# A change to a kernel

A Trainium2 kernel in raw Bass. Each change is traced through the code before it is run; then its result is given, and at the end why.

## The inputs

From the reference program:

~~~python
D_MODEL = 1024
BATCH = 1
SEQ = 512
DEPTH = 2
CHUNK = 64
Q_BLOCK = 128
EPS = 1e-6
NEG_INF = -1e30
MLA_HEADS = 8
QK_NOPE = 64
QK_ROPE = 32
V_HEAD = 64
Q_LORA = 256
KV_LORA = 128
ROPE_THETA = 10000.0
MLA_WIDTH = MLA_HEADS * V_HEAD
POOL_WINDOWS = (2, 4, 8, 16)
POOL_GROUPS = 4
POOL_GROUP_DIM = 64
POOL_WIDTH = POOL_GROUPS * POOL_GROUP_DIM
POOL_MAX_WIN = 16
SGU_BLOCK = 128
SGU_GROUPS = 4
SGU_GROUP_DIM = 64
SGU_WIDTH = SGU_GROUPS * SGU_GROUP_DIM
CONV_K = 3
CONV_WIDTH = 256
N_BRANCH = 4
D_FF = ((8 * D_MODEL + 3 * 256 - 1) // (3 * 256)) * 256
IN_SIZES = (Q_LORA, KV_LORA, QK_ROPE, POOL_WIDTH, SGU_WIDTH, SGU_WIDTH,
            CONV_WIDTH, CONV_WIDTH, CONV_WIDTH, N_BRANCH * D_MODEL)
IN_WIDTH = sum(IN_SIZES)
DEPTH_2 = 1
GRID_W = 64
CTX_LEN = 256
NA_HEADS = 8
NA_HEAD_DIM = 64
NA_WIN_ROWS = 8
NA_WIN_COLS = 16
GLA_HEADS = 4
GLA_DK = 64
GLA_DV = 128
GLA_GATE_RANK = 16
GLA_GATE_TAU = 16.0
GLA_LOG_ALPHA_MIN = -1.0
GLA_CHUNK = 64
N_MOD = 6
def setup_inputs(seed=0):
    out = dict(first_inputs(seed))
    for name, value in second_inputs(seed + 1).items():
        if name != "x":
            out[name + "_2"] = value
    return out
def setup_inputs(seed=0):
    import zlib
    import numpy as np
    out = dict(_drawn_inputs(seed))
    spreads = {}
    factors = {'g_cq': 7.263,
     'g_ckv': 4.575,
     'ctx_2': 5.787,
     'c_ctx_2': 3.493,
     'b_mod_2': 6.276,
     'norm1_g_2': 8.0,
     'norm2_g_2': 8.0,
     'na_q_norm_g_2': 8.0,
     'na_k_norm_g_2': 8.0,
     'na_rpb_2': 8.0,
     'gla_w_alpha_2': 6.223,
     'gla_b_alpha_2': 4.224,
     'gla_norm_g_2': 8.0,
     'w_branch_na_2': 2.981}
    for name, (base, spread) in spreads.items():
        noise = np.random.default_rng([zlib.crc32(name.encode()), seed]).standard_normal(out[name].shape)
        drawn = base * np.exp(spread * noise) if base else spread * noise
        out[name] = __import__('jax').numpy.asarray(drawn.astype(out[name].dtype))
    for name, factor in factors.items():
        out[name] = (out[name] * factor).astype(out[name].dtype)
    return out
~~~

## The kernel

This version passes the check below. Parts that the changes do not touch are left out, as marked.

~~~python
import numpy as np
import concourse.bass as bass
from concourse import mybir
from contextlib import ExitStack
F32 = mybir.dt.float32
F32R = mybir.dt.float32r
ALU = mybir.AluOpType
ACT = mybir.ActivationFunctionType
AXX = mybir.AxisListType.X
P, S, D, KT, TT = 128, 512, 1024, 8, 4
DEPTH, HEADS, FT, CTX = 2, 8, 22, 256
EPS = 1e-6
SCALE_MLA = (64 + 32) ** -0.5
BL = 140
B_CQ, B_KR, B_PIN, B_SU, B_SV, B_CVC, B_CVX, B_CVB = 0, (3, 5), (4, 6), 7, 9, 11, 13, 16
B_UQN, B_UQR, B_UKV, B_HEAD, B_BRA, B_OUT, B_FFN, B_DOWN = 15, 18, 19, 20, 52, 64, 72, 116
# ... lines 17 to 19 left out
USES = [("early", tuple(EARLY_BANK.count(b) for b in range(8))), ("head", (16, 16, 16, 4, 0, 0, 0, 0)),
        ("bra", (4, 4, 4, 4, 0, 0, 0, 0)), ("out", (2, 2, 2, 2, 0, 0, 0, 0)), ("ffn", (11, 11, 11, 11, 0, 0, 0, 0)),
        ("down", (2, 2, 2, 2, 0, 0, 0, 0))]
FIRST_USE, _t = {}, [0] * 8
for _name, _n in USES:
    FIRST_USE[_name] = tuple(_t)
    _t = [a + b for a, b in zip(_t, _n)]
# ... lines 27 to 33 stand in the diff
B2_NA, B2_BRA, B2_OUT, B2_FFN = B2 + N_EARLY, B2 + N_EARLY + 12, B2 + N_EARLY + 24, B2 + N_EARLY + 32
EARLY_2 = [(n, None) for n in ("lr_c", "kgc0", "zc0", "zc1", "zc2", "zc3")]
EARLY_2 += [("lr", 0), ("kg0", 1)] + [(n, None) for n in ("z0", "z1", "z2", "z3", "ks0")]
EARLY_2 += [("kg1", 2), ("kgc1", 2), ("ks1", None)]
EARLY_2 += [(f"vg{j}", 6) for j in range(6)]
# ... lines 39 to 47 left out
IN_TILES = [[(f"att{2 * p + h}_{d}", None) for d in range(2) for h in range(2)] for p in range(2)]
# ... lines 49 to 55 left out
_nth = [n for n, _ in EARLY_2 if n != "kss1"]
# ... lines 57 to 81 left out
C_IDENT, C_ONES, C_ROPE, C_INV, C_WIN, C_EPS, C_MASKQ, C_MASKK, N_CONST = 0, 128, 256, 768, 800, 802, 803, 931, 1059
class Count:
    def __init__(self, sem):
        self.sem, self.base, self.n, self.outer = sem, 0, 0, []
# ... lines 86 to 97 left out
def build(nc, io):
    NB = io["weights"].shape[0]
    ctx = ExitStack()
    with ctx:
# ... lines 102 to 110 left out
        resid = keep("resid", [P, KT, S])
        act_hi_at, act_lo_at = top[0], top[0] + KT * S * 4
        act_hi, act_lo = keep("act_hi", [P, KT, S], F32R), keep("act_lo", [P, KT, S], F32R)
        w_raw = keep("w_raw", [P, 2, 1024])
        w_hi, w_lo = keep("w_hi", [P, 2, 1024], F32R), keep("w_lo", [P, 2, 1024], F32R)
        tmp = keep("tmp", [P, 4, S])
        params_at = top[0]
        params = keep("params", [P, N_PARAM])
        const = keep("const", [P, N_CONST])
        spread = keep("spread", [P, 8, P])
        root, rroot = keep("root", [P, 8]), keep("rroot", [P, 8])
# ... lines 122 to 126 left out
        cs = keep("cs", [P, 2, 8])
        g_pre = keep("g_pre", [P, 8])
        pick = keep("pick", [P, 8])
# ... lines 130 to 154 left out
        early, _ = region(mix_end[0])
# ... lines 156 to 174 left out
        merge, _ = region(mrg_at)
        mrg_hi, mrg_lo = at("mrg_hi", [P, KT, S], phase + 16384, F32R), merge("mrg_lo", [P, KT, S], F32R)
        raw_hi, raw_lo = at("raw_hi", [P, KT, S], phase, F32R), at("raw_lo", [P, KT, S], phase + KT * S * 4, F32R)
# ... lines 178 to 181 left out
        mod_acc = at("mod_acc", [P, 32, P], act_lo_at)
        high, _ = region(rows_pos[0] + 2 * FT * S * 4)
# ... lines 184 to 188 left out
        y_root, y_rroot = spread[:, 0, :], spread[:, 1, :]
# ... lines 190 to 193 left out
        rstd_row, root_row = squares
# ... lines 195 to 216 left out
        bias = lay("bias", [P, 4, TT, 256], 40)
# ... lines 218 to 233 left out
        swap = const[:, C_ROPE:C_ROPE + P]
        ident, ones = const[:, C_IDENT:C_IDENT + P], const[:, C_ONES:C_ONES + P]
        rope = const[:, C_ROPE:C_ROPE + S]
        inv16 = const[:, C_INV:C_INV + 32].rearrange("p (c t) -> p c t", c=2)
        eps = const[:, C_EPS:C_EPS + 1]
# ... lines 239 to 243 left out
        bank = [ctx.enter_context(nc.psum_tensor(f"bank{i}", [P, 512], F32)) for i in range(8)]
        square_acc = bank[5][:, :]
        def sem(name):
            return ctx.enter_context(nc.semaphore(name))
        const_loaded, params_loaded = sem("const_loaded"), sem("params_loaded")
        x_loaded = [sem(f"x_loaded{k}") for k in range(KT)]
        raw_loaded = [sem("raw_loaded0"), sem("raw_loaded1")]
        hi_split, blocks_split, blocks_done = sem("hi_split"), sem("blocks_split"), sem("blocks_done")
        bank_free = [sem(f"bank_free{b}") for b in range(8)]
        x_ready = sem("x_ready")
        y_sq, y_sum, root_done, spread_done, bc_done = (sem(n) for n in (
            "y_sq", "y_sum", "root_done", "spread_done", "bc_done"))
        x_sq, x_summed, x_root = sem("x_sq"), sem("x_summed"), sem("x_root")
# ... lines 257 to 263 stand in the diff
            k_rope_ready = (sem(n) for n in (
                "pooled_ready", "sv_root", "vn_ready", "conv_ready", "small_done", "sgu_ready", "br_hi_ready",
                "br_lo_ready", "q_rope_ready", "k_rope_ready"))
        staged, scored, negmax_ready, prob_ready, prob_turned, prob_t_ready, pv_done, acc_ready = (sem(n) for n in (
            "staged", "scored", "negmax_ready", "prob_ready", "prob_turned", "prob_t_ready", "pv_done", "acc_ready"))
# ... lines 269 to 274 left out
        cs_loaded, cs_ready, mod_used, mods_done, mod_ready = (sem(n) for n in (
            "cs_loaded", "cs_ready", "mod_used", "mods_done", "mod_ready"))
        mod_loaded = [sem(f"mod_loaded{j}") for j in range(4)]
        g_pre_loaded, ident_placed = sem("g_pre_loaded"), sem("ident_placed")
# ... lines 279 to 309 left out
        block = ctx.enter_context(nc.Block())
        @block.sync
        def _(sp):
            weights = io["weights"]
            mods = io["mods"]
# ... lines 315 to 324 stand in the diff
                    for j in range(4):
                        load(BL * l + B_DOWN + 4 * i + j, j % 2)
                        n = 24 * l + 4 * i + j
                        sp.wait_ge(mod_used, n + 3)
                        sp.dma_start(mod_raw[:, j % 2, :], mods[n]).then_inc(mod_loaded[j], 16)
            sp.dma_start(swap, io["swap"]).then_inc(swap_loaded, 16)
            with sp.Fori(B2 // 2, NB // 2) as i:
# ... lines 332 to 336 left out
        def _(pool):
            def split(b, j):
                nc.gpsimd.tensor_tensor(w_hi[:, j, :], w_raw[:, j, :], one[:, 0:1].to_broadcast([P, 1024]), ALU.mult)\
                    .then_inc(hi_split, 1)
                pool.wait_ge(hi_split, b + 1)
                nc.gpsimd.tensor_tensor(w_lo[:, j, :], w_raw[:, j, :], w_hi[:, j, :].bitcast(F32),
# ... lines 343 to 352 stand in the diff
                        pool.wait_ge(raw_loaded[j], 16 * i + 16)
                        pool.wait_ge(blocks_done, 2 * i + j - 1)
                        split(2 * i + j, j)
            def add_scaled_rows(n):
                for k in range(KT):
                    pool.wait_ge(row_scaled, 8 * n + k + 1)
                    nc.gpsimd.tensor_tensor(resid[:, k, :], resid[:, k, :], tmp[:, k % 4, :], ALU.add)\
                        .then_inc(x_ready, 1)
# ... lines 361 to 366 left out
            for b in range(NB // 2 * 2, NB):
                pool.wait_ge(raw_loaded[b % 2], 16 * (b // 2 + 1))
                pool.wait_ge(blocks_done, b - 1)
                split(b, b % 2)
        @block.tensor
        def _(pe):
# ... lines 373 to 382 left out
            def take(b):
                pe.wait_ge(blocks_split, b + 3)
            def free(b, n):
                pe.wait_ge(bank_free[b], n + 1)
            def strip_sums(out, rows, start=True, stop=True):
                for g in range(TT):
                    last = mm(out[32 * g:32 * g + 32, :], ones[:, 0:32], rows[:, g * P:g * P + P], start=start, stop=stop)
                return last
            def strip_rows(out, strips):
                for g in range(TT):
                    last = mm(out[:, g * P:g * P + P], ident[:, 32 * g:32 * g + 1].to_broadcast([P, P]), strips,
                              start=True, stop=True)
                return last
# ... lines 396 to 398 left out
            def y_norm_last(n):
                pe.wait_ge(y_sq, 8 * n + 8)
                strip_sums(bank[7][:, 0:P], squares[1], start=False).then_inc(y_sum, 1)
# ... lines 402 to 404 left out
            def y_norm_spread(n):
                pe.wait_ge(spread_done, n + 1)
                strip_rows(bank[6], y_rroot).then_inc(bc_done, 1)
            def x_norm_sum(n, k):
                pe.wait_ge(x_sq, 8 * n + k + 1 - KT + len(SQUARED_BY_ACT))
                mm(bank[7][:, :], ones, squares[k % 2], start=(k == 0), stop=(k == KT - 1)).then_inc(x_summed, 1)
            def x_norm_added(n):
                pe.wait_ge(x_summed, 8 * n + KT - 1 + 2)
                strip_sums(bank[7][:, 0:P], sum_sq, stop=False)
            def x_norm_rest(n):
                pe.wait_ge(x_sq, 8 * n + len(SQUARED_BY_ACT))
                strip_sums(bank[7][:, 0:P], squares[(KT - 1) % 2], start=False).then_inc(x_summed, 1)
            def x_norm_total(n):
                pe.wait_ge(x_summed, 8 * n + KT - 1 + 2)
                mm(bank[7][:, :], ones, row_squares[:, KT - 2, :], start=True, stop=True).then_inc(x_summed, 1)
# ... lines 420 to 424 left out
            def high_parts(out, slot, tile, rows_hi, rows_lo, start):
                mm(out, w_hi[:, slot, tile * P:tile * P + P], rows_hi, start=start, stop=False)
                mm(out, w_hi[:, slot, tile * P:tile * P + P], rows_lo, start=False, stop=False)
            def low_part(out, slot, tile, rows_hi, stop):
                return mm(out, w_lo[:, slot, tile * P:tile * P + P], rows_hi, start=False, stop=stop)
            def block_product(b, out, slot, rows_hi, rows_lo, ks, start=True, stop=True, norm=None, each=None,
                              amid=None):
                pe.wait_ge(hi_split, b + 1)
                for t, k in enumerate(ks):
                    high_parts(out, slot, t, rows_hi[:, k, :], rows_lo[:, k, :], start and t == 0)
                    if each is not None:
                        each(k)
                if norm is not None:
                    y_norm_first(norm)
                if amid is not None:
                    amid()
                take(b)
                for t, k in enumerate(ks):
                    last = low_part(out, slot, t, rows_hi[:, k, :], stop and k == ks[-1])
# ... lines 444 to 460 stand in the diff
                    pe.wait_ge(hi_split, b + 1)
                    for k in range(KT):
                        mm(out, w_hi[:, slot, k * P:k * P + P], act_hi[:, k, :], start=(k == 0), stop=False)
                    for k in range(4):
                        mm(out, w_hi[:, slot, k * P:k * P + P], act_lo[:, k, :], start=False, stop=False)
                else:
                    for k in range(4, KT):
                        mm(out, w_hi[:, slot, k * P:k * P + P], act_lo[:, k, :], start=False, stop=False)
                    take(b)
                    for k in range(KT):
                        last = low_part(out, slot, k, act_hi[:, k, :], k == KT - 1)
                    last.then_inc(blocks_done, 1)
            def first_two(b, outs, lo0, slot, signal=True):
                take(b)
                take(b + 1)
# ... lines 476 to 491 left out
            def first_from_raw(b0, odd):
                for j in range(2):
                    b, slot, ks = b0 + j, (j + odd) % 2, range(KT - 1 if j == 0 else KT)
                    pe.wait_ge(hi_split, b + 1)
                    for k in ks:
                        pe.wait_ge(raw_lo_ready, 8 * DEPTH + k + 1)
                        high_parts(bank[j][:, :], slot, k, raw_hi[:, k, :], raw_lo[:, k, :], k == 0)
                        if j == 1 and k == 4:
                            pe.wait_ge(x_rroot, 1)
                            strip_rows(bank[7], y_rroot).then_inc(x_strips, 1)
# ... lines 502 to 505 left out
                    if j == 0:
                        x_norm_added(2 * DEPTH + 1)
                        x_norm_rest(2 * DEPTH + 1)
                        pe.wait_ge(raw_lo_ready, 8 * DEPTH + KT)
                        last = product(bank[j][:, :], slot, KT - 1, raw_hi[:, KT - 1, :], raw_lo[:, KT - 1, :], False, True)
                    last.then_inc(blocks_done, 1)
            def second_two(b0, lo0, odd):
                take(b0)
                for k in range(KT + 2):
# ... lines 515 to 519 left out
                    if k == 2:
                        pe.wait_ge(hi_split, b0 + 2)
# ... lines 522 to 576 left out
            def merging(l, b_bra, which, at, odd=0):
                at_hi, at_lo, _, _, _, _, heads_from = at
# ... lines 579 to 592 left out
            def w_out(l, b_out, which, at, odd=0, norm=None):
                _, _, _, _, m_hi, m_lo, _ = at
# ... lines 595 to 605 left out
            def take_bank(name):
                free(BANK_OF[name], USE_OF[name])
# ... lines 608 to 610 left out
            def mod_sums(half, b):
                for g in range(4):
                    last = mm(bank[b][32 * g:32 * g + 32, :], ones[:, 0:32],
                              mod_acc[:, 16 * half:16 * half + 16, 32 * g:32 * g + 32], start=True, stop=True)
                return last
            def context_sums(t):
                if t in (2, 4):
                    pe.wait_ge(ctx_squared, t // 2)
                    for j in range(4):
                        last = mm(bank[6][:, 0:CTX], ones, ctx_sq[:, j, :], start=(t == 2 and j == 0),
# ... lines 621 to 623 left out
                if k == 8:
                    pe.wait_ge(mod_used, 24 * (DEPTH - 1) + 16 + 4)
                    mod_sums(0, 5).then_inc(mods_first, 1)
            def context(out, slot, ks):
                for k in ks:
# ... lines 629 to 652 stand in the diff
                                  range(4 * half, 4 * half + 4), half == 0, half == 1)
                for u, b in ((4, B_PIN[0]), (5, B_PIN[1]), (6, B_SU), (7, B_SU + 1)):
                    if u < 6:
                        k_r(u - 4)
                    if u == 4 and l > 0:
                        pe.wait_ge(mod_ready, l)
                    if u == 6:
                        out = early_bank(u)
                        pe.wait_ge(hi_split, BL * l + b + 1)
# ... lines 662 to 664 left out
                        take(BL * l + b)
                        for k in range(KT):
                            last = low_part(out[:, :], b % 2, k, act_hi[:, k, :], k == KT - 1)
                        last.then_inc(blocks_done, 1)
                        pe.wait_ge(cq_sq, 3 * l + 3)
                    else:
                        full(BL * l + b, early_bank(u)[:, :], b % 2, (raw_hi, raw_lo) if u < 6 else (act_hi, act_lo))
                    if u == 6:
                        for k in range(2):
                            strip_sums(bank[7][:, 0:P], tmp[:, k, :], start=(k == 0), stop=(k == 1))
                        strip_sums(bank[7][:, P:2 * P], tmp[:, 2, :]).then_inc(cq_ss, 1)
                for half in range(2):
                    slot = (B_SV + half) % 2
                    pe.wait_ge(hi_split, BL * l + B_SV + half + 1)
# ... lines 679 to 1189 left out
        def _(act):
# ... lines 1191 to 1193 left out
            def rows_out(n, b0, per, then=None):
                run(root[:, 4:5], ones[:, 0:1], ACT.Sqrt)
                for t in range(KT):
# ... lines 1197 to 1199 left out
                    run(squares[m % 2], bank[m][:, :], ACT.Square).then_inc(y_sq, 1)
                    if t == KT - 1:
                        act.wait_ge(y_sum, 8 * n + 8 + 2)
                        run(y_root, bank[7][:, 0:P], ACT.Sqrt, bias=eps, scale=1.0 / D).then_inc(root_done, 1)
                    run(y[:, t, :], bank[m][:, :], ACT.Copy).then_inc(bank_free[m], 1)
                    if then is not None:
                        then(t)
            def context_norm(t):
                if t in (0, 2):
# ... lines 1209 to 1212 left out
                    run(ctx_sq[:, :, :], ctx_raw[:, 2 * t:2 * t + 4, :], ACT.Square).then_inc(ctx_squared, 1)
                if t == 4:
                    act.wait_ge(f_lo_ready, FT * DEPTH + 2)
                    act.wait_ge(ctx_ss, 2)
                    run(root_row_c, bank[6][:, 0:CTX], ACT.Sqrt, bias=eps, scale=1.0 / D).then_inc(ctx_root, 1)
                if t == 6:
                    act.wait_ge(blocks_done, BL * (DEPTH - 1) + B_DOWN + 3 * 7 + 1)
                    for k in range(KT):
                        act.wait_ge(ctx_t, k + 1)
                        run(hc_hi[:, k, :], ctx_raw[:, k, :], ACT.Identity, bias=mod(M_SHIFT1C, k)).then_inc(ctx_hi, 1)
            def x_squares(n, updated):
                for k in range(KT):
                    updated(k)
                    act.wait_ge(x_summed, 8 * n + k + 1)
                    run(squares[k % 2], resid[:, k, :], ACT.Square).then_inc(x_sq, 1)
            def x_norm(n):
                act.wait_ge(x_summed, 8 * n + 8 + 2)
                run(root_row, bank[7][:, :], ACT.Sqrt, bias=eps, scale=1.0 / D).then_inc(x_root, 1)
            def apply_hi(l):
                for k in range(KT):
                    act.wait_ge(t_ready, 8 * l + k + 1)
                    run(act_hi[:, k, :], bank[NORM_BANK[k % 2]][:, :], ACT.Copy).then_inc(hi_ready, 1)
            def ffn_one(b0, ordinal, f0, i, j):
                act.wait_ge(blocks_done, b0 + 4 * i + 2 * j + 1)
                run(tmp[:, j, :], bank[2 * j][:, :], ACT.Silu).then_inc(bank_free[2 * j], 1)
                act.wait_ge(bank_free[2 * j + 1], ordinal(2 * j + 1) + i + 2)
                run(f_hi[:, 2 * i + j, :], tmp[:, 2 + j, :], ACT.Copy).then_inc(f_hi_ready, 1)
            def ffn(b0, ordinal, f0):
                with act.Fori(1, FT // 2) as i:
                    for j in range(2):
                        ffn_one(b0, ordinal, f0, i, j)
            def ffn_scaled(b0, ordinal, f0):
                with act.Fori(0, FT // 2) as i:
                    for j in range(2):
                        act.wait_ge(bank_free[2 * j], ordinal(2 * j) + i + 2)
                        run(tmp[:, j, :], tmp[:, j, :], ACT.Silu).then_inc(silu_done, 1)
                        act.wait_ge(f_ready, f0 + 2 * i + j + 1)
                        run(f_hi[:, 2 * i + j, :], tmp[:, 2 + j, :], ACT.Copy).then_inc(f_hi_ready, 1)
            def merging(l, b_bra, which, at):
                at_hi, _, gates, _, m_hi, _, _ = at
                with act.Fori(0, 2) as i:
                    for pr in range(2):
# ... lines 1255 to 1257 left out
                            act.wait_ge(bank_free[2 + j], which("bra", 2 + j, 2 * i + pr, l) + 1)
                            run(gates[:, j, :], bank[j][:, :], ACT.Sigmoid).then_inc(bank_free[j], 1)
                        for j in range(2):
                            m = 4 * i + 2 * pr + j
                            act.wait_ge(mrg_ready, 8 * l + m + 1)
# ... lines 1263 to 1300 stand in the diff
                    run(tmp[:, u, :], cq_raw[:, u, :], ACT.Square).then_inc(cq_sq, 1)
                act.wait_ge(cq_ss, l + 1)
                run(cq_roots[:, 0, :], bank[7][:, 0:P], ACT.Sqrt, bias=eps, scale=1.0 / 256)
                run(cq_roots[:, 1, :], bank[7][:, P:2 * P], ACT.Sqrt, bias=eps, scale=1.0 / 128).then_inc(cq_root, 1)
                for u in (6, 7):
                    act.wait_ge(blocks_done, BL * l + B_SU + u - 5)
                    run(s_u[:, u - 6, :], bank[EARLY_BANK[u]][:, :], ACT.Copy).then_inc(bank_free[EARLY_BANK[u]], 1)
                act.wait_ge(blocks_done, BL * l + B_SV + 2)
                for tt in range(TT):
                    run(cv_b[:, tt // 2, tt % 2 * 256:tt % 2 * 256 + 256], bank[tt][:, 0:256], ACT.Square, accum_out=ss_v[:, tt:tt + 1])
                    run(s_v[:, tt, :], bank[tt][:, 0:256], ACT.Copy).then_inc(bank_free[tt], 1)
                for u in range(8, 12):
                    evacuated(u, l)
                run(root_v[:, :], ss_v[:, :], ACT.Sqrt, bias=eps, scale=1.0 / 256).then_inc(sv_root, 1)
                for j in range(3):
                    act.wait_ge(cqn_t, 3 * l + j + 1)
                    run(br_hi[:, j, :], cq_raw[:, j, :], ACT.Copy).then_inc(cqn_hi, 1)
                for u in (12, 13):
                    act.wait_ge(blocks_done, BL * l + B_CVC + u - 11)
                    run(cv_c[:, u % 2, :], bank[EARLY_BANK[u]][:, :], ACT.Copy).then_inc(bank_free[EARLY_BANK[u]], 1)
                act.wait_ge(blocks_done, BL * l + B_UQN + 1)
                for m in range(4):
                    u = 16 + m
                    run(q_nope[:, m, :], bank[EARLY_BANK[u]][:, :], ACT.Copy).then_inc(bank_free[EARLY_BANK[u]], 1)
                for u in (20, 21):
                    act.wait_ge(blocks_done, BL * l + B_CVB + u - 19)
                    run(cv_b[:, u % 2, :], bank[EARLY_BANK[u]][:, :], ACT.Copy).then_inc(bank_free[EARLY_BANK[u]], 1)
                for j in range(2):
                    act.wait_ge(conv_ready, 2 * l + j + 1)
                    run(br_hi[:, 4 + j, :], bank[6 + j][:, :], ACT.Copy).then_inc(br_hi_ready, 1)
                for m in range(4):
                    u = K_NOPE_USE[m]
                    act.wait_ge(k_nope_done, 4 * l + m + 1)
                    run(k_nope[:, m, :], bank[EARLY_BANK[u]][:, :], ACT.Copy).then_inc(bank_free[EARLY_BANK[u]], 1)
# ... lines 1335 to 1343 left out
                for c in range(2):
                    act.wait_ge(sgu_ready, 2 * l + c + 1)
                    run(br_hi[:, 2 + c, :], bank[EARLY_BANK[36 + c]][:, :], ACT.Copy).then_inc(br_hi_ready, 1)
                with act.Fori(0, HEADS // 2) as i:
                    for s in range(2):
# ... lines 1349 to 1358 left out
                        for qt in range(TT):
                            keys, at_p = (qt + 1) * P, qt * (qt + 1) // 2 * P
                            act.wait_ge(negmax_ready, 4 * h + qt + 1)
                            run(prob[:, at_p:at_p + keys], bank[4 + qt][:, 0:keys], ACT.Exp,
                                bias=negmax[:, qt:qt + 1], scale=SCALE_MLA,
# ... lines 1364 to 1367 left out
                        for kt, at_t in ((1, 512), (2, 896)):
                            act.wait_ge(prob_turned, 4 * h + kt + 1)
                            run(prob_t[:, s, at_t:at_t + (TT - kt) * P], bank[4 + kt][:, 0:(TT - kt) * P],
                                ACT.Copy).then_inc(prob_t_ready, 1)
                    act.wait_ge(pv_done, 4 * l + i + 1)
                    run(oa_hi[:, i, :], bank[3][:, :], ACT.Copy).then_inc(oa_hi_ready, 1)
                merging(l, BL * l + B_BRA, use, merge_1)
                rows_out(2 * l, BL * l + B_OUT, 1)
                for k in range(KT):
                    act.wait_ge(x_ready, 16 * l + 8 + k + 1)
                    if k >= 2:
                        act.wait_ge(lo_ready, 16 * l + 8 + k - 1)
                    run(bank[ROW_BANK[k % 2]][:, :], resid[:, k, :], ACT.Copy, scale=col(G_PRE_FFN, k))\
                        .then_inc(row_in_bank, 1)
                    act.wait_ge(row_in_bank, 16 * l + k + 1)
                    run(act_hi[:, k, :], bank[ROW_BANK[k % 2]][:, :], ACT.Copy).then_inc(hi_ready, 1)
                for k in range(KT):
                    run(row_squares[:, k, :], resid[:, k, :], ACT.Square).then_inc(x_sq, 1)
                x_norm(2 * l + 1)
# ... lines 1387 to 1392 stand in the diff
                if l < DEPTH - 1:
                    act.wait_ge(g_pre_loaded, 16 * (l + 1) + 16)
                    for k in range(KT):
                        act.wait_ge(x_ready, 16 * l + 16 + k + 1)
                        if k >= 2:
                            act.wait_ge(raw_lo_ready, 8 * (l + 1) + k - 1)
                        run(bank[BORDER_BANK[k % 2]][:, :], resid[:, k, :], ACT.Copy, scale=g_pre[:, k:k + 1])\
                            .then_inc(row_in_bank, 1)
                        act.wait_ge(row_in_bank, 16 * l + 8 + k + 1)
                        run(raw_hi[:, k, :], bank[BORDER_BANK[k % 2]][:, :], ACT.Copy).then_inc(raw_hi_ready, 1)
                    for k in range(KT):
                        run(row_squares[:, k, :], resid[:, k, :], ACT.Square).then_inc(x_sq, 1)
                else:
                    def context_out(k):
# ... lines 1407 to 1412 left out
                        act.wait_ge(x_ready, 16 * l + 16 + k + 1)
# ... lines 1414 to 1418 left out
            def apply_hi_mod(n, shift, src=lambda k: tmp[:, k % 4, :]):
                for k in range(KT):
                    act.wait_ge(t_ready, 8 * (DEPTH + n) + k + 1)
                    run(act_hi[:, k, :], src(k), ACT.Identity, bias=mod(shift, k)).then_inc(hi_ready, 1)
# ... lines 1423 to 1436 left out
            run(la[:, :, :], la[:, :, :], ACT.Ln, bias=ones[:, 0:1]).then_inc(ln_ready, 1)
# ... lines 1438 to 1441 left out
            for m in range(4):
# ... lines 1443 to 1451 left out
                run(grid(k_na[:, m, 0:S]), raster, ACT.Copy, scale=sec(S_NAK)).then_inc(bank_free[BANK_OF[f"kn{m}"]], 1)
# ... lines 1453 to 1457 left out
            def values_turned(m):
                ready(act, f"vtc{m}")
                run(v_na[:, 0:4, m * P:m * P + P], bank[BANK_OF[f"vt{m}"]][:, :].rearrange("p (t d) -> p t d", t=4),
                    ACT.Copy).then_inc(bank_free[BANK_OF[f"vt{m}"]], 1)
                run(v_na[:, 4:6, m * P:m * P + P],
                    bank[BANK_OF[f"vtc{m}"]][:, 0:CTX].rearrange("p (t d) -> p t d", t=2),
                    ACT.Copy).then_inc(bank_free[BANK_OF[f"vtc{m}"]], 1)
            for m in range(4):
# ... lines 1466 to 1468 left out
                run(grid(v_feat[:, m % 2, 0:S]), bank[BANK_OF[f"vn{m}"]][:, :].rearrange("p (r g c) -> p r g c", r=8, g=8),
                    ACT.Copy).then_inc(bank_free[BANK_OF[f"vn{m}"]], 1)
# ... lines 1471 to 1476 left out
            for j, c in enumerate((0, 2, 1, 3)):
                start, end = (cum, la) if c < 2 else (la, cum)
                act.wait_ge(exps_ready, j + 1)
                run(k_inv[:, c, :], start[:, c, 0:S], ACT.Exp, scale=-1.0).then_inc(exp_step, 1)
# ... lines 1481 to 1536 left out
            def na_exp(n):
                for s in range(2):
                    j = 2 * (n % 2) + s
                    act.wait_ge(na_negmax, 2 * n + s + 1)
                    run(na_prob[:, n % 2, s, :], bank[4 + 2 * (n % 2) + s][:, :], ACT.Exp, bias=negmax[:, j:j + 1],
                        scale=q_scale[:, 2 * (n // 4) + s, n % 4:n % 4 + 1],
# ... lines 1543 to 1599 left out
        def _(dve):
# ... lines 1601 to 1603 left out
            def did(ins):
                step.inc(ins)
                dve.wait_ge(step.sem, step.value())
# ... lines 1607 to 1626 left out
            def x_norm(n):
                dve.wait_ge(step.sem, x_norm_later(n))
# ... lines 1629 to 1654 left out
            def raw_low(l, k):
                dve.wait_ge(raw_hi_ready, 8 * l + k + 1)
                v.scalar_tensor_tensor(raw_lo[:, k, :], resid[:, k, :], g_pre[:, k:k + 1], raw_hi[:, k, :].bitcast(F32),
                                       ALU.mult, ALU.subtract).then_inc(raw_lo_ready, 1)
            def add_rows(gains, x0, then=None):
                def scaled(k):
                    if k >= 4:
                        dve.wait_ge(x_ready, x0 + k - 3)
# ... lines 1663 to 1666 left out
                for k in range(KT):
                    following = scaled(k + 1) if k < KT - 1 and then is None else None
                    dve.wait_ge(step.sem, there)
                    v.tensor_tensor(resid[:, k, :], resid[:, k, :], tmp[:, k % 4, :], ALU.add).then_inc(x_ready, 1)
# ... lines 1671 to 1674 left out
            def ffn_scaled(rstd_there, b0, ordinal, f0):
                with dve.Fori(0, FT // 2) as i:
                    for j in range(2):
# ... lines 1678 to 1689 left out
                        v.tensor_tensor(f_lo[:, 2 * i + j, :], tmp[:, 2 + j, :], f_hi[:, 2 * i + j, :].bitcast(F32),
                                        ALU.subtract).then_inc(f_lo_ready, 1)
            def ffn_one(b0, ordinal, f0, i, j):
# ... lines 1693 to 1698 left out
                v.tensor_tensor(f_lo[:, 2 * i + j, :], tmp[:, 2 + j, :], f_hi[:, 2 * i + j, :].bitcast(F32),
                                ALU.subtract).then_inc(f_lo_ready, 1)
# ... lines 1701 to 1704 left out
            def merging(l, b_bra, which, at):
                at_hi, at_lo, gates, sums, m_hi, m_lo, _ = at
                with dve.Fori(0, 2) as i:
                    step.enter(i, 4)
                    for pr in range(2):
# ... lines 1710 to 1721 left out
                        for j in range(2):
                            m = 4 * i + 2 * pr + j
                            dve.wait_ge(mrg_hi_ready, 8 * l + m + 1)
                            v.tensor_tensor(m_lo[:, m, :], bank[2 + j][:, :], m_hi[:, m, :].bitcast(F32),
                                            ALU.subtract).then_inc(bank_free[2 + j], 1)
# ... lines 1727 to 1765 left out
                                           bank[6][:, CTX:2 * CTX], ALU.mult, ALU.mult).then_inc(ctx_t, 1)
            def context_low():
                for k in range(KT):
                    if k == 6:
                        dve.wait_ge(blocks_done, BL * (DEPTH - 1) + B_DOWN + 3 * 7 + 2)
# ... lines 1771 to 1778 stand in the diff
            for j in range(4):
                v.memset(credit[:, 28 + j:29 + j], 0.0).then_inc(mod_used, 1)
            for j in range(2):
                v.memset(credit[:, 16 + j:17 + j], 0.0).then_inc(y_sum, 1)
                v.memset(credit[:, 18 + j:19 + j], 0.0).then_inc(x_summed, 1)
# ... lines 1784 to 1808 stand in the diff
                    dve.wait_ge(bank_free[EARLY_BANK[u]], use("early", EARLY_BANK[u], EARLY_NTH[u], l) + 2)
                dve.wait_ge(x_bc, l + 1)
                apply(l)
                dve.wait_ge(blocks_done, BL * l + B_PIN[0] + 1)
                v.tensor_tensor(pin[:, 0, 16:], bank[EARLY_BANK[4]][:, :], rstd_row, ALU.mult)\
# ... lines 1814 to 1819 left out
                did(v.tensor_tensor(bank[3][0:96, :], bank[3][0:96, :], rstd_row[0:96, :], ALU.mult))
                v.tensor_tensor(rope_scr[0:32, 0, :], bank[3][0:32, :], rope[0:32, :], ALU.mult)
                v.tensor_tensor(rope_scr[0:32, 1, :], bank[3][64:96, :], rope[64:96, :], ALU.mult)\
                    .then_inc(bank_free[3], 1)
                dve.wait_ge(blocks_done, BL * l + B_PIN[1] + 1)
                v.tensor_tensor(pin[:, 1, 16:], bank[EARLY_BANK[5]][:, :], rstd_row, ALU.mult)\
# ... lines 1826 to 1837 left out
                v.reciprocal(cq_rroots, cq_roots).then_inc(cq_spread, 1)
# ... lines 1839 to 1907 left out
                for j in range(2):
                    dve.wait_ge(br_hi_ready, 6 * l + 1 + j)
                    v.tensor_tensor(br_lo[:, 4 + j, :], bank[6 + j][:, :], br_hi[:, 4 + j, :].bitcast(F32),
                                    ALU.subtract).then_inc(br_lo_ready, 1)
                stage_qk(0, (1,))
                for c in range(2):
                    dve.wait_ge(br_hi_ready, 6 * l + 3 + c)
                    b = EARLY_BANK[34 + c]
                    v.scalar_tensor_tensor(br_lo[:, c, :], bank[b][:, :], col(POOL_SCALE, c), br_hi[:, c, :].bitcast(F32),
                                           ALU.mult, ALU.subtract).then_inc(br_lo_ready, 1)
# ... lines 1918 to 1926 left out
                for c in range(2):
                    dve.wait_ge(br_hi_ready, 6 * l + 5 + c)
                    b = EARLY_BANK[36 + c]
                    v.tensor_tensor(br_lo[:, 2 + c, :], bank[b][:, :], br_hi[:, 2 + c, :].bitcast(F32),
                                    ALU.subtract).then_inc(br_lo_ready, 1)
# ... lines 1932 to 1994 left out
                def rows_low(k):
                    dve.wait_ge(hi_ready, 8 * (2 * l + 1) + k + 1)
                    v.tensor_tensor(act_lo[:, k, :], bank[ROW_BANK[k % 2]][:, :], act_hi[:, k, :].bitcast(F32),
                                    ALU.subtract).then_inc(lo_ready, 1)
                for k in range(KT):
                    if k >= 4:
                        dve.wait_ge(x_ready, 16 * l + 8 + k - 3)
# ... lines 2002 to 2004 left out
                        rows_low(k - 2)
                for k in (KT - 2, KT - 1):
                    rows_low(k)
                squares_total(2 * l + 1, bank[6][:, :])
                rstd_there = x_norm_later(2 * l + 1)
# ... lines 2010 to 2015 stand in the diff
                        dve.wait_ge(ctx_root, 1)
                        v.reciprocal(bank[6][:, CTX:2 * CTX], root_row_c).then_inc(ctx_rstd, 1)
                    if l == DEPTH - 1 and t == 6:
                        context_scaled()
# ... lines 2020 to 2027 left out
                if l < DEPTH - 1:
                    dve.wait_ge(g_pre_loaded, 16 * (l + 1) + 16)
                    def row_low(k):
                        dve.wait_ge(raw_hi_ready, 8 * (l + 1) + k + 1)
                        v.tensor_tensor(raw_lo[:, k, :], bank[BORDER_BANK[k % 2]][:, :], raw_hi[:, k, :].bitcast(F32),
                                        ALU.subtract).then_inc(raw_lo_ready, 1)
                    for k in range(KT):
                        if k >= 4:
                            dve.wait_ge(x_ready, 16 * l + 16 + k - 3)
# ... lines 2037 to 2056 left out
            dve.wait_ge(x_ready, 16 * DEPTH + 8)
            def apply_mod(a, gain, shift):
                def low(k):
# ... lines 2060 to 2062 left out
                    v.scalar_tensor_tensor(act_lo[:, k, :], tmp[:, k % 4, :], mod(shift, k),
                                           act_hi[:, k, :].bitcast(F32), ALU.add, ALU.subtract).then_inc(lo_ready, 1)
# ... lines 2065 to 2121 left out
            for j in range(2):
                read_out(dve, f"kss{j}")
                v.reciprocal(k_rroots[:, 384 * j:384 * j + 384], k_roots[:, 384 * j:384 * j + 384]).then_inc(k_spread, 1)
# ... lines 2125 to 2219 left out
            def na_rows(n):
                p, b = divmod(n, 4)
                for s in range(2):
                    j, scores = 2 * (n % 2) + s, bank[4 + 2 * (n % 2) + s]
                    slot = 2 * (p % 2) + s
                    scale, unscale = (t[:, 2 * p + s, b:b + 1] for t in (q_scale, q_unscale))
# ... lines 2226 to 2483 left out
def kernel(**inputs):
# ... lines 2485 to 2503 left out
    io = {k: nc.dram_tensor(k, v.shape, F32, kind="ExternalInput").ap() for k, v in arrays.items()}
    io["out"] = nc.dram_tensor("out", (KT, P, S), F32, kind="ExternalOutput").ap()
# ... lines 2506 to 2508 left out
~~~

## The check

Each version is built for the chip and then run in the instruction-level simulator with its race detector on. The run must end, and the outputs must be finite and agree with the reference within bounds. A version can fail by a data race, a semaphore race, a deadlock, NaN or inf, wrong values, a read of memory that it has not written, or a refusal by the build. The simulator fills memory that was never written with NaN and refuses most reads of bytes that still belong to an earlier tile.

## Change 1, to the kernel above

~~~diff
--- before.py
+++ after.py
@@ -27,7 +27,7 @@
 BANK_USES = tuple(_t)
 ROW_BANK, BORDER_BANK = (4, 7), (7, 3)
 NORM_BANK = (5, 7)
-SQUARED_BY_ACT = (0, 2, 4, 6, 7)
+SQUARED_BY_ACT = tuple(range(KT))
 Q_ROPE_USE, K_NOPE_USE = (22, 23, 24, 28), (25, 26, 27, 29)
 B2 = DEPTH * BL
 N_EARLY = 25
@@ -257,7 +257,7 @@
         t_ready, hi_ready, lo_ready = sem("t_ready"), sem("hi_ready"), sem("lo_ready")
         raw_hi_ready, raw_lo_ready, x_rstd, x_bc, x_sq_odd, cq_sq = (sem(n) for n in (
             "raw_hi_ready", "raw_lo_ready", "x_rstd", "x_bc", "x_sq_odd", "cq_sq"))
-        x_in_bank = sem("x_in_bank")
+        warm_ready, first_rroot = sem("warm_ready"), sem("first_rroot")
         cq_ss, cq_root, cq_spread, cq_bc, cqn_t, cqn_hi, cqn_lo = (sem(n) for n in (
             "cq_ss", "cq_root", "cq_spread", "cq_bc", "cqn_t", "cqn_hi", "cqn_lo"))
         pooled_ready, sv_root, vn_ready, conv_ready, small_done, sgu_ready, br_hi_ready, br_lo_ready, q_rope_ready, \
@@ -315,10 +315,12 @@
             def load(b, j):
                 sp.wait_ge(blocks_split, b + 1)
                 sp.dma_start(w_raw[:, j, :], weights[b]).then_inc(raw_loaded[j], 16)
+            sp.dma_start(w_raw[:, 0, :], weights[0]).then_inc(raw_loaded[0], 16)
             for k in range(KT):
                 sp.dma_start(resid[:, k, :], io["x"][k]).then_inc(x_loaded[k], 16)
-            with sp.Fori(0, DEPTH) as l:
-                with sp.Fori(0, B_DOWN // 2) as i:
+            sp.dma_start(w_raw[:, 1, :], weights[1]).then_inc(raw_loaded[1], 16)
+            for l in range(DEPTH):
+                with sp.Fori(0 if l else 1, B_DOWN // 2) as i:
                     for j in range(2):
                         load(BL * l + 2 * i + j, j)
                 with sp.Fori(0, (BL - B_DOWN) // 4) as i:
@@ -343,10 +345,6 @@
                                         ALU.subtract).then_inc(blocks_split, 1)
             nc.gpsimd.memset(one[:, 0:1], 1.0).then_inc(blocks_split, 1)
             nc.gpsimd.memset(one[:, 1:2], 1.0).then_inc(blocks_split, 1)
-            pool.wait_ge(blocks_split, 2)
-            for j in range(2):
-                pool.wait_ge(raw_loaded[j], 16)
-                split(j, j)
             def split_pairs(first, end):
                 with pool.Fori(first, end) as i:
                     for j in range(2):
@@ -444,17 +442,18 @@
                 last.then_inc(blocks_done, 1)
             def full(b, out, slot, rows=(act_hi, act_lo), amid=None):
                 block_product(b, out, slot, rows[0], rows[1], range(KT), amid=amid)
-            def full_first(b, out, slot):
+            def first_behind_rows(b, out, slot):
                 pe.wait_ge(hi_split, b + 1)
-                for k in range(KT):
-                    pe.wait_ge(raw_hi_ready, k + 1)
-                    mm(out, w_hi[:, slot, k * P:k * P + P], raw_hi[:, k, :], start=(k == 0), stop=False)
-                take(b)
-                for k in range(KT):
-                    low_part(out, slot, k, raw_hi[:, k, :], False)
-                for k in range(KT):
-                    pe.wait_ge(raw_lo_ready, k + 1)
-                    last = mm(out, w_hi[:, slot, k * P:k * P + P], raw_lo[:, k, :], start=False, stop=(k == KT - 1))
+                for k in range(KT + 1):
+                    if k < KT:
+                        pe.wait_ge(raw_hi_ready, k + 1)
+                        mm(out, w_hi[:, slot, k * P:k * P + P], raw_hi[:, k, :], start=(k == 0), stop=False)
+                        if k == 0:
+                            take(b)
+                        low_part(out, slot, k, raw_hi[:, k, :], False)
+                    if k > 0:
+                        pe.wait_ge(raw_lo_ready, k)
+                        last = mm(out, w_hi[:, slot, k * P - P:k * P], raw_lo[:, k - 1, :], start=False, stop=(k == KT))
                 last.then_inc(blocks_done, 1)
             def half_full(b, out, slot, half):
                 if half == 0:
@@ -629,24 +628,31 @@
                     pe.wait_ge(ctx_lo, k + 1)
                     last = product(out[:, 0:CTX], slot, k, hc_hi[:, k, :], hc_lo[:, k, :], k == 0, k == KT - 1)
                 return last
+            pe.wait_ge(warm_ready, 1)
+            for _ in range(4):
+                mm(bank[7][:, :], mod_acc[:, 0, :], mod_acc[:, 0:4, :], start=True, stop=True)
+            free(0, 0)
+            first_behind_rows(B_CQ, bank[0][:, :], B_CQ % 2)
             pe.wait_ge(const_loaded, 16)
-            mm(bank[7][:, :], ones, rope, start=True, stop=True)
-            for k in range(KT):
-                if k in SQUARED_BY_ACT:
-                    pe.wait_ge(x_sq, SQUARED_BY_ACT.index(k) + 1)
-                else:
-                    pe.wait_ge(x_sq_odd, k // 2 + 1)
-                mm(bank[7][:, :], ones, tmp[:, k % 4, :], start=(k == 0), stop=(k == KT - 1)).then_inc(x_summed, 1)
-            free(0, 0)
-            full_first(B_CQ, bank[0][:, :], B_CQ % 2)
+            def first_square(k):
+                pe.wait_ge(x_sq, k + 1)
+                strip_sums(bank[7][:, 0:P], tmp[:, k % 4, :], k == 0, k == KT - 1).then_inc(x_summed, 1)
+            def first_squares():
+                for k in range(4, KT):
+                    first_square(k)
             free(1, 0)
-            full(B_CQ + 1, bank[1][:, :], (B_CQ + 1) % 2, (raw_hi, raw_lo))
+            block_product(B_CQ + 1, bank[1][:, :], (B_CQ + 1) % 2, raw_hi, raw_lo, range(KT),
+                          each=lambda k: first_square(k - 4) if k >= 4 else None, amid=first_squares)
+            def first_broadcast(k):
+                if k == 4:
+                    pe.wait_ge(first_rroot, 1)
+                    strip_rows(bank[6], y_rroot).then_inc(x_bc, 1)
             for l in range(DEPTH):
                 def early_bank(u):
                     free(EARLY_BANK[u], use("early", EARLY_BANK[u], EARLY_NTH[u], l))
                     return bank[EARLY_BANK[u]]
-                full(BL * l + B_CQ + 2, early_bank(2)[:, :], (B_CQ + 2) % 2, (raw_hi, raw_lo),
-                     (lambda: x_norm_total(2 * l)) if l > 0 else None)
+                block_product(BL * l + B_CQ + 2, early_bank(2)[:, :], (B_CQ + 2) % 2, raw_hi, raw_lo, range(KT),
+                              each=None if l else first_broadcast, amid=(lambda: x_norm_total(2 * l)) if l else None)
                 kr_out = early_bank(3)
                 def k_r(half):
                     block_product(BL * l + B_KR[half], kr_out[:, :], B_KR[half] % 2, raw_hi, raw_lo,
@@ -1263,38 +1269,41 @@
                             run(m_hi[:, m, :], bank[2 + j][:, :], ACT.Copy).then_inc(mrg_hi_ready, 1)
             def out_of(name, dst, func=ACT.Copy, cols=S, part=slice(0, P), at_col=0, **kw):
                 run(dst, bank[BANK_OF[name]][part, at_col:at_col + cols], func, **kw).then_inc(bank_free[BANK_OF[name]], 1)
-            act.dma_start(const[:, :], io["const"]).then_inc(const_loaded, 16)
             act.dma_start(g_pre[:, :], io["g_pre"][0]).then_inc(g_pre_loaded, 16)
             act.dma_start(cs[:, :, :], io["cs"]).then_inc(cs_loaded, 16)
-            act.wait_ge(const_loaded, 16)
-            run(root[:, 5:6], ones[:, 0:1], ACT.Silu)
             def raw_high(l, k):
                 run(raw_hi[:, k, :], resid[:, k, :], ACT.Copy, scale=g_pre[:, k:k + 1]).then_inc(raw_hi_ready, 1)
             act.wait_ge(g_pre_loaded, 16)
+            def weights_high(b):
+                act.wait_ge(raw_loaded[b], 16)
+                run(w_hi[:, b, :], w_raw[:, b, :], ACT.Copy).then_inc(hi_split, 1)
+            weights_high(0)
             for k in range(KT):
-                act.wait_ge(x_ready, k + 1)
-                if k in SQUARED_BY_ACT:
-                    if k >= 4:
-                        act.wait_ge(x_summed, k - 4 + 1 + 2)
-                    run(tmp[:, k % 4, :], resid[:, k, :], ACT.Square).then_inc(x_sq, 1)
-                if k < 4:
-                    raw_high(0, k)
-                elif k > 4:
-                    run(bank[k - 3][:, :], resid[:, k - 1, :], ACT.Copy, scale=g_pre[:, k - 1:k]).then_inc(x_in_bank, 1)
-                    act.wait_ge(x_in_bank, k - 4)
-                    run(raw_hi[:, k - 1, :], bank[k - 3][:, :], ACT.Copy).then_inc(raw_hi_ready, 1)
-            run(bank[5][:, :], resid[:, KT - 1, :], ACT.Copy, scale=g_pre[:, KT - 1:KT]).then_inc(x_in_bank, 1)
-            act.wait_ge(x_in_bank, 4)
-            run(raw_hi[:, KT - 1, :], bank[5][:, :], ACT.Copy).then_inc(raw_hi_ready, 1)
-            act.wait_ge(cs_loaded, 16)
-            run(cs[:, :, :], cs[:, :, :], ACT.Silu).then_inc(cs_ready, 1)
+                act.wait_ge(x_loaded[k], 16)
+                raw_high(0, k)
+                if k == 4:
+                    act.dma_start(const[:, :], io["const"]).then_inc(const_loaded, 16)
+            weights_high(1)
+            for k in range(KT):
+                if k >= 4:
+                    act.wait_ge(x_summed, k - 4 + 1 + 2)
+                run(tmp[:, k % 4, :], resid[:, k, :], ACT.Square).then_inc(x_sq, 1)
+            act.wait_ge(const_loaded, 16)
             run(root[:, 5:6], ones[:, 0:1], ACT.Sqrt)
             for l in range(DEPTH):
-                x_norm(2 * l)
+                if l > 0:
+                    x_norm(2 * l)
+                else:
+                    act.wait_ge(x_summed, 8 + 2)
+                    run(y_root, bank[7][:, 0:P], ACT.Sqrt, bias=eps, scale=1.0 / D).then_inc(x_root, 1)
                 act.wait_ge(x_ready, 16 * l + 8)
                 act.dma_start(params[:, :], io["params"][l]).then_inc(params_loaded, 16)
-                act.wait_ge(x_rstd, l + 1)
-                run(bank[6][:, :], rstd_row, ACT.Copy).then_inc(x_bc, 1)
+                if l > 0:
+                    act.wait_ge(x_rstd, l + 1)
+                    run(bank[6][:, :], rstd_row, ACT.Copy).then_inc(x_bc, 1)
+                else:
+                    act.wait_ge(x_bc, 1)
+                    run(rstd_row, bank[6][:, :], ACT.Copy).then_inc(x_rstd, 1)
                 apply_hi(l)
                 for u in range(3):
                     act.wait_ge(bank_free[u], use("early", u, 0, l) + 2)
@@ -1387,6 +1396,9 @@
                 if l == DEPTH - 1:
                     act.dma_start(ctx_raw[:, :, :], io["ctx"]).then_inc(ctx_loaded, 16)
                     act.dma_start(second[:, :], io["second"]).then_inc(second_loaded, 16)
+                if l == 0:
+                    act.wait_ge(cs_loaded, 16)
+                    run(cs[:, :, :], cs[:, :, :], ACT.Silu).then_inc(cs_ready, 1)
                 ffn_scaled(BL * l + B_FFN, lambda b: use("ffn", b, 0, l), FT * l)
                 act.dma_start(g_pre[:, :], io["g_pre"][l + 1]).then_inc(g_pre_loaded, 16)
                 rows_out(2 * l + 1, BL * l + B_DOWN, 3, context_norm if l == DEPTH - 1 else None)
@@ -1771,8 +1783,7 @@
                     dve.wait_ge(ctx_hi, k + 1)
                     v.scalar_tensor_tensor(hc_lo[:, k, :], ctx_raw[:, k, :], mod(M_SHIFT1C, k),
                                            hc_hi[:, k, :].bitcast(F32), ALU.add, ALU.subtract).then_inc(ctx_lo, 1)
-            did(v.memset(pick[:, :], 0.0))
-            did(v.memset(pick[:, 3:4], 1.0))
+            v.memset(mod_acc[:, 0:4, :], 1.0).then_inc(warm_ready, 1)
             for b in range(8):
                 v.memset(credit[:, b:b + 1], 0.0).then_inc(bank_free[b], 1)
             v.memset(mx[:, :], 0.0).then_inc(acc_ready, 1)
@@ -1784,25 +1795,24 @@
             for j in range(2):
                 v.memset(negmax[:, j:j + 1], 0.0).then_inc(f_lo_ready, 1)
                 v.memset(rinv[:, j:j + 1], 0.0).then_inc(mrg_lo_ready, 1)
+            def weights_low(b):
+                dve.wait_ge(hi_split, b + 1)
+                v.tensor_tensor(w_lo[:, b, :], w_raw[:, b, :], w_hi[:, b, :].bitcast(F32), ALU.subtract)\
+                    .then_inc(blocks_split, 1)
+            dve.wait_ge(blocks_split, 2)
+            weights_low(0)
+            dve.wait_ge(g_pre_loaded, 16)
             for k in range(KT):
                 dve.wait_ge(x_loaded[k], 16)
                 v.memset(credit[:, 20 + k:21 + k], 0.0).then_inc(x_ready, 1)
-                if k not in SQUARED_BY_ACT:
-                    if k >= 4:
-                        dve.wait_ge(x_summed, k - 4 + 1 + 2)
-                    v.tensor_tensor(tmp[:, k % 4, :], resid[:, k, :], resid[:, k, :], ALU.mult).then_inc(x_sq_odd, 1)
-                    if k == 3:
-                        dve.wait_ge(g_pre_loaded, 16)
-                    if k >= 3:
-                        for j in (k - 3, k - 2):
-                            raw_low(0, j)
-            for k in range(4, KT):
-                dve.wait_ge(raw_hi_ready, k + 1)
-                v.tensor_tensor(raw_lo[:, k, :], bank[k - 2][:, :], raw_hi[:, k, :].bitcast(F32), ALU.subtract)\
-                    .then_inc(raw_lo_ready, 1)
+                raw_low(0, k)
+            weights_low(1)
             for l in range(DEPTH):
                 dve.wait_ge(x_root, 2 * l + 1)
-                v.reciprocal(rstd_row, root_row).then_inc(x_rstd, 1)
+                if l > 0:
+                    v.reciprocal(rstd_row, root_row).then_inc(x_rstd, 1)
+                else:
+                    v.reciprocal(y_rroot, y_root).then_inc(first_rroot, 1)
                 dve.wait_ge(x_rstd, l + 1)
                 latent(l, 0)
                 def evacuated(u):
@@ -2010,6 +2020,8 @@
                 ffn_scaled(rstd_there, BL * l + B_FFN, lambda b: use("ffn", b, 0, l), FT * l)
                 dve.wait_ge(f_lo_ready, FT * l + FT + 2)
                 def beside(t):
+                    if l == 0 and t == 0:
+                        dve.wait_ge(cs_ready, 1)
                     if l < DEPTH - 1 or t < KT - 1:
                         modulation(l, range(3 * t, 3 * t + 3))
                     if l == DEPTH - 1 and t == 5:
~~~

### Trace

1. The diff, in order.
- `SQUARED_BY_ACT` becomes all eight tiles; this feeds the `x_sq` offsets.
- `x_in_bank` goes; `warm_ready` and `first_rroot` come.
- SP: blocks 0 and 1 go to `w_raw` without a credit, `l` is unrolled, and loads start at i=1 for l=0.
- Pool: the wait on `blocks_split` and `split(0)`, `split(1)` go.
- PE: `first_behind_rows`, four warm matmuls into bank 7, strip sums of squares during block 1, and a strip broadcast into bank 6 during block 2.
- ACT: `weights_high(0/1)` on `w_hi` and `hi_split`; waits on `x_loaded`; the const load and the cs Silu move; the l=0 norm changes.
- DVE: the `pick` memsets go; `mod_acc` memset, `weights_low(0/1)` on `blocks_split`, all `raw_low(0, k)`, `first_rroot`, and a `cs_ready` wait.

2. `SQUARED_BY_ACT`: `x_norm_sum` waits `8 * n + k + 1 - KT + len(SQUARED_BY_ACT)`, which is 8n+k+1 with length 8. `x_norm_rest` waits 8n+8. First norm: ACT raises `x_sq` eight times, with no odd tiles on DVE. The later `x_sq` totals are eight per norm, so norm n starts at 8n. The counts agree.

3. SP: blocks 0 and 1 raise `raw_loaded[0]` and `raw_loaded[1]` to 16. At l=0, i=1, j=0, `load(2, 0)` waits `blocks_split` 3, which is two Pool credits plus block 0's low part, and raises `raw_loaded[0]` to 32. `load(3, 1)` waits 4. At l=1 the loop starts at i=0, block 140. No block is skipped.

4. First products. PE waits `warm_ready`, set by the memset that writes exactly `mod_acc[:, 0:4, :]`, the bytes the warm matmuls read: 4 x 128 = 512 columns, one bank. Block 0 waits `hi_split` 1. At k=0 it waits `raw_hi_ready` 1 and `take(0)`, `blocks_split` 3. At k=4 it needs `raw_hi_ready` 5 and `raw_lo_ready` 4. At k=8 it needs `raw_lo_ready` 8 and closes the group with `stop=(k == KT)`. Each of the 24 products is issued once, and start occurs only at k=0.

5. Is there a cycle? ACT reaches `weights_high(0)`, the rows and `weights_high(1)` on DMA waits alone. DVE `weights_low(0)` waits Pool's two credits and `hi_split` 1. `raw_low(0, k)` waits ACT. ACT's squares 4 to 7 wait `x_summed` 3 to 6. PE raises `x_summed` past the two credits with `first_square(0..3)` at k=4..7 of block 1, which need only squares 0 to 3. `first_squares` then takes 4 to 7 and the total is 10, which ACT awaits for Sqrt. The circle closes nowhere.

6. The first norm. `strip_sums` writes quadrants 32g of bank 7, start only on k=0, so each quadrant accumulates eight tiles. ACT reads `bank[7][:, 0:P]` into `y_root` after 10, DVE makes `y_rroot` and raises `first_rroot`, PE broadcasts to bank 6 and raises `x_bc`, and ACT copies to `rstd_row` and raises `x_rstd`. DVE waits `x_rstd` 1 before `latent`. Each read is behind its writer. `ones` and `ident` follow PE's `const_loaded` wait.

7. Are the DVE `x_summed` credits ordered with PE's increments, given that ACT no longer waits `x_ready`? PE reaches `first_square` only after block 0, which needs `raw_lo_ready` 8, issued on DVE after those credit memsets, and DVE's queue is in order. That ordering holds.

8. Now the shared weight semaphores. Formerly Pool alone raised `hi_split` and, after its two credits, `blocks_split`. Now ACT raises `hi_split` to 1 and 2, and Pool continues from block 2. In `split_pairs`, the first trip for block 2 is i=1, j=0: `pool.wait_ge(raw_loaded[j], 16 * i + 16)` is 32, and `pool.wait_ge(blocks_done, 2 * i + j - 1)` is 1. The call of `split_pairs` is among the lines left out; the diff adds no wait there.

9. Does either wait imply that ACT has finished `weights_high(1)`? `raw_loaded[0]` at 32 follows `blocks_split` 3, block 0's low part. It does not follow ACT's `weights_high(1)`. `blocks_done` at 1 follows block 0: `raw_hi_ready` 8, `raw_lo_ready` 8, `hi_split` 1. On ACT, `weights_high(1)` comes after `raw_high(0, 7)`, and it also waits `raw_loaded[1]`. Neither wait covers it.

10. So Pool's high part of block 2 and ACT's high part of block 1 are unordered, and both raise `hi_split` from 1. PE's block 1 waits `hi_split` 2, and DVE's `weights_low(1)` waits `hi_split` 2. If ACT's `weights_high(1)` comes late, Pool's increment meets both waits and `w_hi[:, 1, :]` is read unwritten.

11. The same for `blocks_split`. Pool's own `pool.wait_ge(hi_split, b + 1)` is 3 for block 2, so it needs both increments, but it does not wait for DVE's `weights_low(1)`. Pool's low part of block 2 can thus bring the count to 4 before DVE does. `take(1)` waits 4 and SP's `load(3, 1)` waits 4, so `w_lo[:, 1, :]` could be read early and `w_raw[:, 1, :]` overwritten under DVE. Block 3 waits `blocks_done` 2, so the exposure ends there.

12. Does the usual timing hide it? ACT's `weights_high(1)` follows its last row directly, while Pool's two-operand pass over 1024 elements begins only after block 0. The right increment usually comes first, so the values would probably be right. The order remains one of timing, not of a wait.

13. Remaining places. The cs Silu precedes `ffn_scaled` on ACT at l=0, and DVE waits `cs_ready` before the first `modulation` in `beside`; this closes. The uses of `pick`, if any remain, are in lines left out. `w_hi` slot 0 rewritten by Pool is behind `blocks_done` 1, which closes that.

14. Forecast: the first fault expected is the semaphore race on `hi_split`, where ACT's increment for block 1 and Pool's for block 2 can each meet the wait for 2, followed by its twin on `blocks_split`. Data races in slot 1 are consequences of it. No deadlock or count error was found, so a detector that judges order rather than timing should stop here.

Verdict before the run: it fails with a semaphore race (chance of passing: 12 in 100).

### Result

The version failed with a semaphore race.

~~~text
SemaphoreRace: Pool (I-435) increments semaphore 112:hi_split from 2 to 3 and is not ordered after DVE (I-10582)'s wait for it >= 2, which can be met by Activation (I-8949) (incremented it to 2) and also by this update: on hardware the wait may pass after either.
~~~

## Trying a fix

Steps 8 to 11 found this: Pool's 2-to-3 increment of `hi_split` is block 2's, Activation's to 2 is `weights_high(1)`, and DVE waits in `weights_low(1)`. Pool needs one wait for `blocks_split` 4 before `split_pairs`, ordering it behind both engines' increments.

~~~diff
--- before.py
+++ after.py
@@ -346,4 +346,5 @@
             nc.gpsimd.memset(one[:, 0:1], 1.0).then_inc(blocks_split, 1)
             nc.gpsimd.memset(one[:, 1:2], 1.0).then_inc(blocks_split, 1)
+            pool.wait_ge(blocks_split, 4)
             def split_pairs(first, end):
                 with pool.Fori(first, end) as i:
~~~

Count 4 is Pool's two credits plus DVE's two low parts; the second follows Activation's `hi_split` 2. Pool's increments to `hi_split` 3 and `blocks_split` 5 then follow all that the earlier waits counted, which also closes the twin. Nothing in blocks 0 and 1 waits for block 2, so no cycle appears. The remaining risk is a second fault in left-out lines, such as users of `pick`, `x_sq_odd` or the moved `cs_ready`. Chance of passing: 82 in 100.

The patched version passed the check.

The run confirms that the wait removes the reported race and, in the simulator, that it adds no deadlock; the patched version was not run on a chip. The patch cures the fault and keeps the early split on ACT and DVE. It gives up possible overlap: Pool's high part of block 2, for one, can no longer run beside DVE's `weights_low(1)`. The `blocks_split` twin was never reported, so its cure rests on the code.

## Why change 1 failed

For a wait for at least a count, an uncounted increment is safe when it is ordered after the wait, or after the increments that the wait counted. The message gives the race; the missing order comes from the code. Before the change Pool alone raised `hi_split`, in sequence.

A chip could be harmed: if ACT finishes `weights_high(1)` after Pool's high part of block 2, DVE and PE could read `w_hi[:, 1, :]` unwritten. Such an order was not run.

The trace in hindsight. Steps 9 and 10 decided it: neither Pool wait covers `weights_high(1)`. One closing claim is false. Step 11: "Block 3 waits `blocks_done` 2, so the exposure ends there." `blocks_done` 2 follows `take(1)`, a wait for `blocks_split` 4 that Pool's block 2 can itself meet; `raw_loaded[1]` at 32 follows `load(3, 1)`, the same wait. So DVE's `weights_low(1)` may still be pending.

Step 8 rested on the left-out call of `split_pairs`; step 12 was an estimate, though the message's 2 to 3 agrees with it. The pass also bears out, in the simulator, step 5's finding of no cycle.

To carry over. When the first increments of a counting semaphore move to another engine, check that the engine which continues the count waits, directly or through another count, for the last moved increment, or that its increments come after every wait that they could meet in place of a moved one; DMA and product counts for other blocks need not imply that.
